# A change to a kernel

A Trainium2 kernel in raw Bass. Each change is traced through the code before it is run; then its result is given, and at the end why.

## The inputs

From the reference program:

~~~python
D_MODEL = 1024
BATCH = 1
SEQ = 512
DEPTH = 1
DEC_BATCH = 8
DEC_SEQ = 1
PAST_LEN = 256
PAGE_SIZE = 128
SSD_EXPAND = 2
D_INNER = SSD_EXPAND * D_MODEL
SSD_HEAD_DIM = 64
SSD_HEADS = D_INNER // SSD_HEAD_DIM
SSD_GROUPS = 4
SSD_HPG = SSD_HEADS // SSD_GROUPS
SSD_STATE = 128
SSD_CONV = 4
SSD_CONV_DIM = D_INNER + 2 * SSD_GROUPS * SSD_STATE
SSD_CHUNK = 128
NSA_HEADS = 16
NSA_KV_HEADS = 4
NSA_GQ = NSA_HEADS // NSA_KV_HEADS
NSA_HEAD_DIM = 64
CMP_LEN = 32
CMP_STRIDE = 16
CMP_RATIO = CMP_LEN // CMP_STRIDE
CMP_HIDDEN = 2 * NSA_HEAD_DIM
SEL_BLOCK = 64
SEL_TOPN = 16
SEL_FORCE = 1.0e4
WINDOW = 512
QUERY_BLOCK = 128
MEM_TOKENS = 256
MEM_HEADS = 4
MEM_HEAD_DIM = 256
D_FF = 2816
FFN_CONV = 3
ROPE_THETA = 10000.0
EPS = 1e-6
N_BRANCH = 3
IN_SIZES = (D_INNER, SSD_CONV_DIM, SSD_HEADS, NSA_HEADS * NSA_HEAD_DIM,
            6 * NSA_KV_HEADS * NSA_HEAD_DIM, 3 * NSA_HEADS, MEM_HEADS * MEM_HEAD_DIM,
            N_BRANCH * D_MODEL)
D_IN_PROJ = sum(IN_SIZES)
~~~

The reference program's inputs, by name, type and shape:

~~~text
x_prompt: float32 [1, 512, 1024]
x_sample: float32 [8, 1, 1024]
cache_nsa_cmp_k: float32 [1, 20, 128, 4, 64]
cache_nsa_cmp_v: float32 [1, 20, 128, 4, 64]
cache_nsa_sel_k: float32 [1, 20, 128, 4, 64]
cache_nsa_sel_v: float32 [1, 20, 128, 4, 64]
state_nsa_win_k: float32 [1, 8, 256, 4, 64]
state_nsa_win_v: float32 [1, 8, 256, 4, 64]
state_ssd_conv: float32 [1, 8, 3, 3072]
state_ssd: float32 [1, 8, 32, 64, 128]
cache_mem_k: float32 [1, 8, 256, 4, 256]
cache_mem_v: float32 [1, 8, 256, 4, 256]
state_ffn_conv: float32 [1, 8, 2, 5632]
page_table: int32 [8, 2]
mem_prompt: float32 [1, 256, 1024]
norm_mix: float32 [1, 1024]
w_in: float32 [1, 1024, 11856]
b_merge: float32 [1, 3, 1024]
ssd_conv_w: float32 [1, 4, 3072]
ssd_conv_b: float32 [1, 3072]
ssd_dt_bias: float32 [1, 32]
ssd_a_log: float32 [1, 32]
ssd_d: float32 [1, 32]
ssd_norm: float32 [1, 2048]
w_ssd_o: float32 [1, 2048, 1024]
nsa_q_norm: float32 [1, 64]
nsa_k_norm: float32 [1, 3, 64]
cmp_k_pe: float32 [1, 32, 64]
cmp_k_w1: float32 [1, 2048, 128]
cmp_k_w2: float32 [1, 128, 64]
cmp_v_pe: float32 [1, 32, 64]
cmp_v_w1: float32 [1, 2048, 128]
cmp_v_w2: float32 [1, 128, 64]
w_nsa_o: float32 [1, 1024, 1024]
mem_norm: float32 [1, 1024]
w_mem_kv: float32 [1, 1024, 2048]
mem_q_norm: float32 [1, 256]
mem_k_norm: float32 [1, 256]
w_mem_o: float32 [1, 1024, 1024]
w_out: float32 [1, 1024, 1024]
norm_ffn: float32 [1, 1024]
w_up: float32 [1, 1024, 5632]
ffn_conv_w: float32 [1, 3, 5632]
ffn_conv_b: float32 [1, 5632]
w_down: float32 [1, 2816, 1024]
~~~

## The kernel

This version passes the check below. Parts that the changes do not touch are left out, as marked.

~~~python
from contextlib import ExitStack
import numpy as np
import concourse.bass as bass
from concourse import mybir
F32 = mybir.dt.float32
F32R = mybir.dt.float32r
BF16 = mybir.dt.bfloat16
I32 = mybir.dt.int32
ACT = mybir.ActivationFunctionType
ALU = mybir.AluOpType
AX_X = mybir.AxisListType.X
P = 128
D_MODEL = 1024
SEQ = 512
DEC = 8
COLS = SEQ + DEC
PAST = 256
PAGE = 128
PAGES = PAST // PAGE
KC = D_MODEL // P
TT = SEQ // P
D_INNER = 2048
DI = D_INNER // P
SSD_HEADS = 32
GROUPS = 4
HPG = SSD_HEADS // GROUPS
# ... lines 27 to 29 left out
XBC = (D_INNER + 2 * GROUPS * STATE) // P
HEADS = 16
KV = 4
GQ = HEADS // KV
HD = 64
CMP_LEN = 32
CMP_STRIDE = 16
NCP = SEQ // CMP_STRIDE - 1
NCS = PAST // CMP_STRIDE - 1
MEM = 256
MEM_HEADS = 4
D_FF = 2816
FC = D_FF // P
FCONV = 3
# ... lines 44 to 46 left out
ROWS = DEC * HEADS
PROMPT = slice(0, SEQ)
SAMPLE = slice(SEQ, COLS)
class Order:
    def __init__(self, eng, sem):
        self.eng, self.sem, self.base, self.n = eng, sem, 0, 0
# ... lines 53 to 63 left out
class Stage:
    taken = []
    def __init__(self, nc, ctx):
        self.nc, self.ctx = nc, ctx
    def sb(self, name, shape, dt=F32):
        return self.ctx.enter_context(self.nc.sbuf_tensor(name, shape, dt))
    def here(self):
        return -(-self.nc.sbuf_base // 32) * 32
    def over(self, name, shape, dt, offset):
        return self.nc.alloc_sbuf_tensor_at(name, shape, dt, offset=offset)
    def ps(self, name, shape):
        return self.ctx.enter_context(self.nc.psum_tensor(name, shape, F32))
    def sem(self, name):
        sem = self.nc.alloc_semaphore(name)
        Stage.taken.append(sem)
        return sem
    @staticmethod
    def hold(semaphores):
        for sem in semaphores:
            Stage.taken.remove(sem)
    @staticmethod
    def retire_semaphores(nc):
        nc.clear_and_free_semaphores(Stage.taken)
        Stage.taken.clear()
        nc.all_engine_barrier()
# ... lines 89 to 96 left out
class SplitWeights:
    def __init__(self, s, name, w_dram, raw=None, rings_of=None):
        self.w, self.kin, self.tiles = w_dram, w_dram.shape[2], w_dram.shape[0]
# ... lines 100 to 109 left out
        self.begun = False
# ... lines 111 to 121 left out
        self.begun = True
# ... lines 123 to 136 left out
        self.begun = True
        self.load(sp)
        self.begun = False
# ... lines 140 to 167 left out
    def write_ahead(self, act, i, u, last):
        for b in range(u * self.per, (u + 1) * self.per):
# ... lines 170 to 175 stand in the diff
    def write_low_of(self, pool, i, u):
        pool.wait_ge(self.high, i * 2 + (u + 1))
        pool.tensor_tensor(self.ring[:, u, 1], self.raw[:, u], self.ring[:, u, 0].bitcast(F32),
                           ALU.subtract).then_inc(self.low, 1)
# ... lines 180 to 190 left out
    def multiply_pair(self, pe, out, x, parts, ready):
        for k in range(KC):
            pe.wait_ge(ready, k + 1)
# ... lines 194 to 235 left out
def norm_columns(nc, name, src, src_dram, dst, gain, ones, eps, chunks, parts, width, following):
    with ExitStack() as ctx:
# ... lines 238 to 283 left out
        def _(dve):
# ... lines 285 to 289 left out
            for k in range(chunks):
# ... lines 291 to 294 left out
                if k:
# ... lines 296 to 302 stand in the diff
    turns = (2 + DI + XBC) // 2
    assert Z_FIRST + 2 * rounds == DI and lead + SIX * rounds == 2 * turns
    with ExitStack() as ctx:
        s = Stage(nc, ctx)
# ... lines 307 to 309 left out
        pp = s.ps("ssd_pp", [P, 2, 2, 512])
# ... lines 311 to 317 stand in the diff
        x_landed = [s.sem(f"nx_landed{n}") for n in range(PIECES)]
        first_landed, rest_landed = s.sem("consts_first"), s.sem("consts_rest")
        squared, summed, logged, scaled, normed, high, low = (s.sem("nx_" + v) for v in (
            "squared", "summed", "logged", "scaled", "normed", "high", "low"))
        state_landed, evacuated, convolved = s.sem("ssd_state_landed"), s.sem("ssd_evacuated"), s.sem("ssd_convolved")
        dve_order, stored, silu_done = s.sem("ssd_dve"), s.sem("ssd_stored"), s.sem("ssd_silu_done")
        block = ctx.enter_context(nc.Block())
        @block.sync
        def _(sp):
            sp.dma_start(tiles_of_c[0][:], d["consts_first"]).then_inc(first_landed, 16)
# ... lines 328 to 332 left out
            steps.load(sp)
            sp.dma_start(conv_s[:], d["ssd_state_conv"]).then_inc(state_landed, 16)
# ... lines 335 to 347 stand in the diff
                with pe.Fori(first, stop) as i:
# ... lines 349 to 358 left out
            pe.wait_ge(rest_landed, 16)
# ... lines 360 to 365 left out
        def _(act):
            act.dma_start(tiles_of_c[1][:], d["consts_rest"]).then_inc(rest_landed, 16)
# ... lines 368 to 384 left out
            act.wait_ge(rest_landed, 16)
# ... lines 386 to 430 left out
        def _(dve):
# ... lines 432 to 449 left out
            dve.wait_ge(rest_landed, 16)
# ... lines 451 to 454 left out
            def convolve(t, b, q):
# ... lines 456 to 469 left out
                dve.tensor_copy(at(tails, t), pad[:, b, SEQ:SEQ + CONV - 1]).then_inc(convolved, 1)
# ... lines 471 to 476 left out
                o.leave(rounds)
# ... lines 478 to 483 stand in the diff
        self.d, self.c, self.dt_raw, self.dxs = d, c, dt_raw, dxs
        self.ec, self.wend, self.cdec, self.log_dt_cum, self.dtr = ec, wend, cdec, log_dt_cum, dtr
# ... lines 486 to 496 left out
        self.dve_order, self.act_order, self.pe_order, self.ready, self.exped, self.expand_landed, self.rows_stored = (
            s.sem("dt_" + n) for n in ("dve", "act", "pe", "ready", "exped", "expand_landed", "rows_stored"))
# ... lines 499 to 501 left out
    def dve_all(self, dve):
        H = SSD_HEADS
        c, dt_raw, dxs, both, dtar, dts, dta = self.c, self.dt_raw, self.dxs, self.both, self.dtar, self.dts, self.dta
        t, ab, e, sq, p, a, cum, dend = (self.t, self.ab, self.e, self.sq, self.p, self.a, self.cum, self.dend)
        wend, log_dt_cum, dtr, cumt = self.wend, self.log_dt_cum, self.dtr, self.cumt
        act_order, pe_order, ready, exped = self.act_order, self.pe_order, self.ready, self.exped
# ... lines 508 to 538 left out
        dve.tensor_copy(cumt[:], pct[0:H, :]).then_inc(ready, 1)
        dve.wait_ge(exped, 1)
# ... lines 541 to 549 left out
    def act_c(self, act):
        act.wait_ge(self.ready, 1)
        act.activation(self.both[:, 1, :], self.dta[:, SAMPLE], ACT.Exp).then_inc(self.act_order, 1)
    def act_d(self, act):
        act.wait_ge(self.ready, 3)
# ... lines 555 to 557 left out
        act.activation(self.log_dt_cum[:], self.log_dt_cum[:], ACT.Ln).then_inc(self.exped, 1)
        act.dma_start(self.d["cum_rows"].rearrange("k (h i) -> h k i", h=SSD_HEADS),
                      self.cumt[:].rearrange("h (k i) -> h k i", k=TT)).then_inc(self.rows_stored, 16)
    def pe_rows(self, pe):
        H = SSD_HEADS
        pe.wait_ge(self.ready, 1)
# ... lines 564 to 567 left out
    def pe_sums(self, pe):
        tri, ones = self.c["tri"], self.c["ones"]
        pe.wait_ge(self.ready, 2)
        rows = self.dtar[:]
# ... lines 572 to 578 left out
        pe.wait_ge(self.expand_landed, 16)
        for k in range(DI):
# ... lines 581 to 587 stand in the diff
    G2 = GROUPS // 2
    STEPS = GROUPS * TT
    AHEAD = 4
    OUT = 2
    PAIRS = HC // OUT
# ... lines 593 to 599 stand in the diff
        y = s.over("sc_y", [P, HPG, HEAD_P], F32, y_at)
        yx = s.sb("sc_yx", [P, 2, XC, P])
        state = s.sb("sc_state", [P, GROUPS, W])
# ... lines 603 to 609 stand in the diff
        pcb = s.ps("sc_pcb", [P, 4, P])
        px = s.ps("sc_px", [P, HPG, HEAD_P])
        pyd = s.ps("sc_pyd", [P, HPG, HEAD_P])
        pyo = s.ps("sc_pyo", [P, HPG, HEAD_P])
        pst = s.ps("sc_pst", [P, HPG, HEAD_P])
# ... lines 615 to 622 stand in the diff
            "turned", "weighed_d", "gained", "gated", "dve"))
# ... lines 624 to 632 stand in the diff
        def of_state(name, v):
            g, k, _ = where(v)
            h0 = (k % 2) * HC
            return d[name][g * 2 + k // 2, :, h0:h0 + HC, :]
        @block.sync
# ... lines 638 to 647 stand in the diff
                    sp.wait_ge(mixed_up, v + 1)
                    load_rows(v + AHEAD)
                if v + AHEAD == STEPS:
                    sp.wait_ge(conv_stored, 32)
# ... lines 652 to 654 left out
                sp.dma_start(of_state("out_s_ssd", v), ring[:, v % TT]).then_inc(stored[v % TT], 16)
                if v + TT < STEPS:
                    sp.wait_ge(stored[v % TT], 16 * (v // TT + 1))
                    sp.dma_start(ring[:, v % TT], of_state("ssd_state", v + TT)).then_inc(landed[v % TT], 16)
            sp.wait_ge(state_done, STEPS)
            sp.dma_start(d["out_p_ssd"], state[:]).then_inc(prompt_stored, 16)
            for k in range(TT):
                sp.wait_ge(stored[k], 16 * GROUPS)
            sp.wait_ge(prompt_stored, 16)
        @block.gpsimd
# ... lines 665 to 671 stand in the diff
                col = SEQ + g * 2 + k // 2
                for n in range(2):
                    first = DI + n * GROUPS + (k % 2) * G2
                    ins = pool.tensor_tensor(diag[:, v % 2, n], c["ident"][:].unsqueeze(1).broadcast_to([P, G2, P]),
                                             xbct[:, first:first + G2, col:col + 1].broadcast_to([P, G2, P]), ALU.mult)
                ins.then_inc(diag_ready, 1)
            def gate(v):
                g, k, pos = where(v)
# ... lines 680 to 682 left out
            def scale(v):
                g, k, _ = where(v)
                pool.wait_ge(carried, v + 1)
                if k:
                    pool.wait_ge(state_done, v)
                    st = state[:, g].rearrange("p (a b) -> p a b", a=HPG)
                    pool.tensor_tensor(st, st, cdec[:, k, g * HPG:(g + 1) * HPG].unsqueeze(2).broadcast_to(
                        [P, HPG, HEAD_P]), ALU.mult).then_inc(scaled, 1)
            def mix(v):
                pool.wait_ge(taken, v + 1)
# ... lines 693 to 703 stand in the diff
                if v:
                    gate(v - 1)
# ... lines 706 to 713 stand in the diff
                if v + 2 < STEPS:
                    hide_future(v + 2)
                    pool.wait_ge(on_rows, v + 1)
                    diagonals(v + 2)
            gate(STEPS - 1)
        @block.tensor
        def _(pe):
            def front(v):
                g, k, pos = where(v)
                b, cc = xbct[:, DI + g, pos], xbct[:, DI + GROUPS + g, pos]
                if v:
                    pe.wait_ge(ready, v)
# ... lines 726 to 730 left out
                mm.then_inc(fronted, 1)
# ... lines 732 to 745 left out
            for v in range(STEPS):
                g, k, pos = where(v)
# ... lines 748 to 752 left out
                pe.wait_ge(ready, v + 1)
# ... lines 754 to 761 left out
                pe.wait_ge(mixed_up, v + 1)
# ... lines 763 to 769 left out
        def _(act):
            act.preload_act_table(ACT.Exp)
            def times_d(v):
                g, k, pos = where(v)
                if v >= 2:
                    act.wait_ge(gated, v - 1)
                for j in range(XC):
                    ins = act.activation(yx[:, v % 2, j, :], xbct[:, g * XC + j, pos], ACT.Copy,
                                         scale=c["ssd_d"][:, g * XC + j:g * XC + j + 1])
                ins.then_inc(weighed_d, 1)
            def decays(v):
# ... lines 781 to 787 stand in the diff
                g, k, _ = where(v)
                act.wait_ge(fronted, v + 1)
                if v >= 2:
                    act.wait_ge(multiplied, v - 1)
                act.copy(br[:, v % 2], pcb[:, 0:2, :])
                act.copy(xt[:, v % 2], px[:]).then_inc(taken, 1)
            def outers(v):
                g, k, _ = where(v)
                act.wait_ge(on_rows, v + 1)
                for n in range(HC):
                    q = v * PAIRS + n // OUT
                    if n % OUT == 0 and q >= 2:
                        act.wait_ge(stepped, q - 1)
                    ch = (k % 2) * HC + n
                    ins = act.activation(xb[:, q % 2, n % OUT, :], pbs[:, 0, n // (HC // G2)], ACT.Copy,
                                         scale=xdt_s[:, ch, g * 2 + k // 2:g * 2 + k // 2 + 1])
# ... lines 804 to 812 stand in the diff
                    decays(v + 1)
                times_d(v)
                if v + 1 < STEPS:
# ... lines 816 to 822 stand in the diff
            o = Order(dve, dve_order)
            def of_heads(t, v):
                g, k, _ = where(v)
                return t[:, k, g * HPG:(g + 1) * HPG].unsqueeze(2).broadcast_to([P, HPG, HEAD_P])
            def weigh(v):
                dve.wait_ge(taken, v + 1)
                dve.tensor_tensor(xend[:, v % 2], px[:], of_heads(wend, v), ALU.mult).then_inc(ready, 1)
# ... lines 830 to 853 left out
            def add_dx(v):
                dve.wait_ge(turned, v + 1)
                dve.wait_ge(weighed_d, v + 1)
                dve.tensor_tensor(yx[:, v % 2], yx[:, v % 2], pt, ALU.add).then_inc(gained, 1)
            def take_in(v):
# ... lines 859 to 861 left out
                if k:
                    o(dve.tensor_tensor(y[:], pyo[:], of_heads(ec, v), ALU.mult))
                    o.settle()
                    dve.tensor_tensor(y[:], y[:], pyd[:], ALU.add).then_inc(y_done, 1)
                    dve.wait_ge(scaled, g * (TT - 1) + k)
                    dve.tensor_tensor(st, st, pst[:], ALU.add).then_inc(state_done, 1)
                else:
# ... lines 869 to 879 stand in the diff
                    add_dx(v - 1)
                    read_state(v)
                    if v + 1 < STEPS:
# ... lines 883 to 897 stand in the diff
        sq = s.sb("ms_sq", [P, 2, COLS])
# ... lines 899 to 904 left out
        gained, high, low, gated, evacuated, weighed = (s.sem("ms_" + x) for x in (
            "gained", "src_high", "src_low", "gated", "evacuated", "weighed"))
        w.begun = True
        block = ctx.enter_context(nc.Block())
        @block.sync
        def _(sp):
            w.load(sp)
            for b in range(2):
                sp.wait_ge(w.low, w.total - 1 + b)
                following.load_piece(sp, 0, b)
# ... lines 915 to 922 stand in the diff
                if t >= 2:
                    pe.wait_ge(gated, t - 1)
                w.multiply(pe, t // 2, t % 2, lambda m: pg[:, t % 2, m, 0:HALF], h, 0, HALF_PARTS)
            pe.wait_ge(summed, DI)
# ... lines 927 to 930 left out
            pe.wait_ge(low, DI)
# ... lines 932 to 938 left out
        def _(act):
            act.preload_act_table(ACT.Sigmoid)
            def square(k):
                if k >= 3:
                    act.wait_ge(summed, k - 1)
                act.activation(sq[:, k % 2, :] if k else acc[:], zt[:, k, :], ACT.Square).then_inc(squared, 1)
            def take_high(k):
# ... lines 946 to 952 stand in the diff
                w.write_ahead(act, t // 2, t % 2, False)
                w.finished(act, t // 2, t % 2)
                act.activation(halves(mixed[:, t, :]), pg[:, t % 2, :, 0:HALF], ACT.Sigmoid,
                               bias=c["b_merge"][:, t:t + 1]).then_inc(gated, 1)
            take_high(DI - 1)
# ... lines 958 to 968 left out
        def _(dve):
            dve.memset(r[0:1, 0:1], 0.0).then_inc(evacuated, 2)
            dve.memset(r[0:1, 1:2], 0.0).then_inc(summed, 1)
            def take_low(k):
                dve.wait_ge(high, k + 1)
                dve.tensor_tensor(split[:, 1, k, :], zt[:, k, :], split[:, 0, k, :].bitcast(F32), ALU.subtract).then_inc(
                    low, 1)
            for k in range(DI):
                dve.wait_ge(squared, k + 1)
                dve.tensor_scalar(zt[:, k, :], zt[:, k, :], c["ssd_norm"][:, k:k + 1], None, ALU.mult).then_inc(gained, 1)
                if k:
                    dve.wait_ge(summed, k)
                    dve.tensor_tensor(acc[:], acc[:], sq[:, k % 2, :], ALU.add).then_inc(summed, 1)
# ... lines 982 to 994 left out
NR = NQ + KV
CK, CV, SV = NR, NR + 2, NR + 4
CMP_P = KV * NCP
CMP_S = KV * DEC * NCS
QK_SCALE = HD ** -0.5
class CompressedPages:
    def __init__(self, s, d):
        self.d = d
        self.rows = s.sb("cp_rows", [P, 2, DEC * PAGES, KV, CMP_STRIDE // 2, PAGE // CMP_STRIDE])
# ... lines 1004 to 1008 left out
    def load(self, sp, n):
# ... lines 1010 to 1012 left out
        page = sp.value_load(self.table[0:1, n:n + 1], min_val=0, max_val=pools[0].shape[0] - 1)
# ... lines 1014 to 1020 stand in the diff
        r = s.sb("nq_r", [P, COLS])
        n = s.sb("nq_n", [P, 2, COLS])
        t2 = s.sb("nq_t2", [P, COLS])
        assert nc.sbuf_base <= end, (nc.sbuf_base, end)
# ... lines 1025 to 1027 left out
        evacuated, stored, squared, summed, logged, scaled, normed, turned = (s.sem("nq_" + x) for x in (
# ... lines 1029 to 1032 left out
        def turns(eng, turn):
# ... lines 1034 to 1037 left out
            with eng.Fori(NR // 2 + 1, w.tiles // 2 - 1) as i:
                turn(i, (), (), False)
            turn(w.tiles // 2 - 1, (), (), True)
# ... lines 1041 to 1046 stand in the diff
                if t - 2 < DEC * PAGES:
                    pages.load(sp, t - 2)
            sp.wait_ge(rotated, NR)
            sp.dma_start(d["out_k"], qk[:, NQ:NR, :]).then_inc(stored, 16)
# ... lines 1051 to 1073 left out
        def _(act):
# ... lines 1075 to 1077 left out
            def turn(i, norm, rotate, last):
                for u in range(2):
                    t = i * 2 + u
                    if u in norm:
                        act.wait_ge(evacuated, t + 2)
                        act.activation(sq[:], at(qk, t - 1), ACT.Square).then_inc(squared, 1)
                    w.write_ahead(act, i, u, last)
                    if u in norm:
# ... lines 1086 to 1088 left out
                        act.activation(halves(r[:]), pss[:, :, 0:HALF], ACT.Ln, scale=1.0 / HD,
                                       bias=c["eps"][:, 0:1]).then_inc(logged, 1)
# ... lines 1091 to 1099 stand in the diff
            dve.wait_ge(tables_landed, 16 * len(tables))
# ... lines 1101 to 1107 left out
            def rotate_tile(t, u):
                dve.wait_ge(normed, t + 1)
                dve.tensor_tensor(at(qk, t), n[:, u, :], c["cos"][:], ALU.mult).then_inc(times_cos, 1)
# ... lines 1111 to 1113 left out
                dve.tensor_tensor(at(qk, t), at(qk, t), t2[:], ALU.add).then_inc(rotated, 1)
# ... lines 1115 to 1126 left out
            for dst, first, stop in ((qk, NR // 2 + 1, SV // 2), (vt, SV // 2, w.tiles // 2)):
                with dve.Fori(first, stop) as i:
# ... lines 1129 to 1135 stand in the diff
    CHUNKS = PAST // CMP_STRIDE
# ... lines 1137 to 1139 left out
    with ExitStack() as ctx:
        s = Stage(nc, ctx)
# ... lines 1142 to 1148 stand in the diff
        n = s.sb("cm_n", [P, NP_ALL])
# ... lines 1150 to 1155 left out
        pa = s.ps("cm_pa", [P, 2, 512])
# ... lines 1157 to 1163 stand in the diff
        rows_done, rows_out, gates_done, gates_out, gates_laid = (s.sem("tr_" + x) for x in (
            "rows_done", "rows_out", "gates_done", "gates_out", "stored"))
        block = ctx.enter_context(nc.Block())
        parts = ((0, CMP_P), (CMP_P, NP_ALL))
        rows = [(slice(i * P, (i + 1) * P), P) for i in range(TT)] + [(SAMPLE, DEC)]
        def lanes(kind):
            return flat[:, kind, 0:LANES * STEP].rearrange("p (l x) -> p l x", l=LANES)
        def lay_rows(eng, kind, par):
            for kv in range(KV):
                src = qk[(kv % 2) * HD:(kv % 2 + 1) * HD, CK + 2 * kind + kv // 2, PROMPT].rearrange(
                    "p (n l two) -> p l n two", l=LANES, two=2)[:, :, :, par]
                ins = eng.tensor_copy(lanes(kind)[par * HD:(par + 1) * HD, :, kv * 32:(kv + 1) * 32], src)
# ... lines 1176 to 1185 stand in the diff
        def _(pool):
            pool.memset(flat[:, :, LANES * STEP:], 0.0).then_inc(turned[0], 1)
# ... lines 1188 to 1190 left out
        def _(pe):
# ... lines 1192 to 1200 left out
            for kind in range(2):
                pe.wait_ge(w_landed[kind], 16)
# ... lines 1203 to 1212 left out
                pe.wait_ge(pages.landed[kind], 16 * DEC * PAGES)
# ... lines 1214 to 1218 left out
            pe.wait_ge(w2_landed, 16)
            pe.wait_ge(hidden, 2)
            pe.wait_ge(rows_out, 1 + len(rows))
# ... lines 1222 to 1313 left out
def attend_prompt(nc, d, c, qk, vr, gates, kct, vcp, ot, kt_sel, vt, v_landed, following):
    PAIRS = KV // 2
    JOBS = [None] + [(i, (b,)) for i in (3, 2) for b in range(2)] + [(i, (0, 1)) for i in (1, 0)]
# ... lines 1317 to 1320 left out
    with ExitStack() as ctx:
# ... lines 1322 to 1334 left out
        copied, scored, shifted, exped = (s.sem("ap_" + x) for x in ("copied", "scored", "shifted", "exped"))
# ... lines 1336 to 1497 left out
        def _(dve):
# ... lines 1499 to 1551 left out
            def evacuate(g, ch, j, first=False):
# ... lines 1553 to 1556 left out
                rows, w = (slice(0, NCP), SEQ) if j == 0 else (slice(0, P), len(JOBS[j][1]) * width(j))
# ... lines 1558 to 1600 left out
        def _(act):
# ... lines 1602 to 1617 left out
            def evacuate(g, ch, j, first=False):
# ... lines 1619 to 1622 left out
                rows, w = (slice(0, NCP), SEQ) if j == 0 else (slice(0, P), len(JOBS[j][1]) * width(j))
# ... lines 1624 to 1641 left out
def merge_nsa(nc, d, c, w, qk, vr, gates_s, kct, vcs, ot, split, kt, vt, v_landed, h, mixed, mem, squares, mem_split,
# ... lines 1643 to 1647 left out
    with ExitStack() as ctx:
# ... lines 1649 to 1681 left out
        scored, shifted, exped, weighted, turned, taken, valued, summed, o_done, o_turned, dve_steps = (
            s.sem("as_" + x) for x in ("scored", "shifted", "exped", "weighted", "turned", "taken", "valued", "summed",
                                       "o_done", "o_turned", "dve"))
        gated, opened, multiplied, evacuated, high, low, o_placed = (s.sem("mn_" + x) for x in (
            "gated", "opened", "multiplied", "evacuated", "src_high", "src_low", "o_placed"))
# ... lines 1687 to 1691 left out
        def _(sp):
# ... lines 1693 to 1697 left out
            def values(n):
                part = slice(n * DEC // 2, (n + 1) * DEC // 2)
                sp.dma_start(vt[:, part], d["win_v"][:, part]).then_inc(vw_landed, 16)
# ... lines 1701 to 1719 left out
            for b in range(2):
                sp.wait_ge(w.low, w.total - 1 + b)
                following.load_piece(sp, 0, b)
        @block.gpsimd
        def _(pool):
# ... lines 1725 to 1732 stand in the diff
            def gates(t):
# ... lines 1734 to 1753 left out
            def values(b):
                pe.wait_ge(taken, b + 1)
# ... lines 1756 to 1765 left out
            pe.matmul(pcs[:, 0:CMP_S], q64, kct[0:HD, CMP_P:], start=True, stop=True).then_inc(cmp_scored, 1)
# ... lines 1767 to 1879 left out
        def _(dve):
            steps = Order(dve, dve_steps)
# ... lines 1882 to 1892 left out
            def weigh(b):
                dve.wait_ge(exped, b + 1)
                do(dve.reciprocal(st[:, 3:4], st[:, 2:3]))
                do(dve.tensor_tensor(st[:, 3:4], st[:, 3:4], gates_s[:, 1 + b:2 + b], ALU.mult))
                do(dve.tensor_scalar(wt, wt, st[:, 3:4], None, ALU.mult))
                dve.tensor_scalar(wn[:], c["own_seq"][:], wt[:, PAST:PAST + 1], None, ALU.mult).then_inc(weighted, 1)
# ... lines 1899 to 1975 left out
        following.begun = True
def project_mem(nc, d, c, h, mem, mk, mvt, mv, qm, w, ring, landed, following, spare):
    KB = MEM // P
    TILES = 3 * MC
    HEADS_K, JOBS = MEM_HEADS, 2 * MEM_HEADS
    FIRST_V = 2 * MC
    with ExitStack() as ctx:
# ... lines 1983 to 1989 left out
        evacuated, squared, gathered, summed, logged, scaled, normed = (s.sem("mp_" + x) for x in (
            "evacuated", "squared", "gathered", "summed", "logged", "scaled", "normed"))
        rows_done, rows_out, stored = s.sem("mp_rows"), s.sem("mp_rows_out"), s.sem("mp_stored")
# ... lines 1993 to 2009 left out
        def _(sp):
# ... lines 2011 to 2015 left out
            for q in range(MC + SLOTS, TILES):
# ... lines 2017 to 2019 left out
                if u == SLOTS:
                    sp.wait_ge(normed, HEADS_K)
                    sp.dma_start(d["out_mem_k"], mk).then_inc(stored, 16)
                piece(q)
            for b in range(2):
                sp.wait_ge(w.low, w.total - 1 + b)
                following.load_piece(sp, 0, b)
            sp.wait_ge(evacuated, TILES)
            sp.dma_start(d["out_mem_v"], mvt).then_inc(stored, 16)
# ... lines 2029 to 2036 stand in the diff
                pe.wait_ge(evacuated, FIRST_V + t + 1)
# ... lines 2038 to 2061 left out
        def _(act):
# ... lines 2063 to 2084 left out
            following.write_first_after(act, w)
        @block.vector
        def _(dve):
            def take_rows(t):
                dve.wait_ge(rows_done, t + 1)
                dve.tensor_copy(mv[:, :, t * P:(t + 1) * P], pv[:, t % 2, 0:KB, :]).then_inc(rows_out, 1)
            for q in range(TILES):
                _, dst, at_q, parts = shape(q)
                dve.wait_ge(w.used, q + 1)
                n, width = len(parts), parts[0].stop
                dve.tensor_copy(dst[:, at_q, :].rearrange("p (a n) -> p a n", a=n), pp[:, q % 2, 0:n, 0:width]).then_inc(
                    evacuated, 1)
                if q + 2 < TILES:
                    w.write_low_of(dve, (q + 2) // 2, q % 2)
# ... lines 2099 to 2107 left out
                if j is not None:
# ... lines 2109 to 2112 left out
                    dve.tensor_tensor(both[:, 0:width], sq[:, 0, 0:width], sq[:, 1, 0:width], ALU.add).then_inc(gathered, 1)
# ... lines 2114 to 2117 left out
        following.begun = True
def memory_branch(nc, d, c, h, om, both, mk, mv, qm, mixed, mixed_split, w, ring, landed, following, gate, spare):
    KB = MEM // P
    QUERIES = 2 * P
    JOBS = MEM_HEADS * TT // 2
    BEFORE = KC - 2
    with ExitStack() as ctx:
# ... lines 2125 to 2143 left out
        scored, shifted, exped, weighted, turned, taken, summed, written, dve_order = (s.sem("mb_" + x) for x in (
# ... lines 2145 to 2148 left out
        gated, opened, src_high, src_low, evacuated, mixed_high, mixed_low = (s.sem("mb_" + x) for x in (
            "gated", "opened", "src_high", "src_low", "evacuated", "mixed_high", "mixed_low"))
        block = ctx.enter_context(nc.Block())
        @block.gpsimd
        def _(pool):
            pool.memset(zeros, 0.0).then_inc(zeroed, 1)
# ... lines 2155 to 2162 stand in the diff
                sp.wait_ge(w.low, q - 1)
                w.load_piece(sp, q // 2, q % 2)
# ... lines 2165 to 2179 left out
        def _(pe):
            ident = c["ident"]
            def gates(t):
# ... lines 2183 to 2185 left out
            def scores(j):
                hd, i0 = j // 2, 2 * (j % 2)
                if j >= 2:
                    pe.wait_ge(exped, j - 1)
# ... lines 2190 to 2194 left out
            def turn_weights(j):
                pe.wait_ge(weighted, j + 1)
                if j:
                    pe.wait_ge(taken, j)
# ... lines 2199 to 2213 left out
            def sample(n):
                q, rows, dst = n % DEC, qd if n < DEC else wd, sample_scores if n < DEC else sample_values
# ... lines 2216 to 2330 left out
        def _(dve):
# ... lines 2332 to 2340 left out
            def weigh(j):
                u = j % 2
                dve.wait_ge(exped, j + 1)
                o(dve.reciprocal(den[:, u], den[:, u]))
                o.settle()
                dve.tensor_tensor(wj[:, u], wj[:, u], den[:, u].unsqueeze(2).broadcast_to([P, 2, MEM]),
                                  ALU.mult).then_inc(weighted, 1)
# ... lines 2348 to 2396 left out
        following.begun = True
def finish_layer(nc, d, c, h, x, split, act_t, w_out, w_up, w_down, spare, end):
    with ExitStack() as ctx:
# ... lines 2400 to 2408 left out
        tails = s.sb("up_tails", [P, FC, 2, FCONV - 1])
        conv_s = s.sb("up_conv_s", [P, FC, 2, DEC * FCONV])
# ... lines 2411 to 2418 left out
        evacuated, convolved, silued, dve_order, state_landed, stored, made, out_high, out_low = (
# ... lines 2420 to 2662 left out
NSA_CONSTANTS = {
# ... lines 2664 to 2674 left out
def build_layer(nc, d):
    both = (PROMPT, SAMPLE)
    Stage.taken.clear()
    with ExitStack() as whole:
        top = Stage(nc, whole)
        c, tiles_of_c = {}, []
# ... lines 2681 to 2684 left out
        mixed, gates_raw = top.sb("mixed", [P, KC, COLS]), top.sb("gates_raw", [3 * HEADS, COLS])
        chunk = 4 * KC * P
        ring_at = (nc.sbuf_usable_end - 6 * chunk) // 32 * 32
        shared = Ring(top.over("mm_raw", [P, 2, KC, P], F32, ring_at + 4 * chunk),
                     top.over("mm_ring", [P, 2, 2, KC, P], F32R, ring_at))
        with ExitStack() as ctx:
            s = Stage(nc, ctx)
            w_ssd_merge, w_qk = (SplitWeights(s, n, d[x], rings_of=shared) for n, x in (("ms", "w_ssd_merge"), ("nq", "w_qk")))
            zt, r = s.sb("zt", [P, DI, COLS]), s.sb("zr", [P, COLS])
            with ExitStack() as inner:
                s = Stage(nc, inner)
                xbct = s.sb("xbct", [P, XBC, COLS])
# ... lines 2697 to 2702 stand in the diff
                    "ec", "wend", "cdec", "log_dt_cum", "dtr"))
                dxs = s.sb("dxs", [P, DI, 2, DEC])
                with ExitStack() as rings:
# ... lines 2706 to 2713 stand in the diff
            ot = s.sb("ot", [P, KC, COLS])
            with ExitStack() as inner:
                s = Stage(nc, inner)
                nsa = {n: s.sb("c_" + n, shape) for n, shape in NSA_CONSTANTS.items()}
                qk_at = s.here()
                qk = s.sb("qk", [P, SV, COLS])
                vr = s.sb("vr", [P, TT + 1, 2 * KV * HD])
                gates, gates_s = s.sb("gates", [P, TT, 3 * HEADS]), s.sb("gates_s", [ROWS, 3])
                kct, vcp, vcs = s.sb("kct", [P, CMP_P + CMP_S]), s.sb("vcp", [P, KV, HD]), s.sb("vcs", [P, KV, HD])
                c.update(nsa)
# ... lines 2724 to 2731 stand in the diff
                kt_sel = s.sb("kt_sel", [P, 2, DEC, PAST + 1])
                vt_at = s.here()
                vt, v_landed = s.sb("as_vt", [P, DEC, PAGES, KV * HD]), s.sem("as_v_landed")
# ... lines 2735 to 2744 left out
            with ExitStack() as branch:
# ... lines 2746 to 2756 left out
                spare = s.sb("mem_spare", [P, 2 * KC * MEM])
# ... lines 2758 to 2769 left out
def tiles(w):
# ... lines 2771 to 2785 left out
def constants():
    f = np.float32
    i = np.arange(P)
    pos = np.concatenate([np.arange(SEQ), np.full(DEC, PAST)]).astype(f)
# ... lines 2790 to 2800 left out
    end = np.arange(NCP) * CMP_STRIDE + CMP_LEN - 1
# ... lines 2802 to 2855 left out
        "w_qk": tiles(np.concatenate([wq, sk, wk, ck, cv, sv, wv], axis=1)),
# ... lines 2857 to 2915 left out
def build_program(nc, arrays):
# ... lines 2917 to 2921 left out
    d["cum_rows"] = nc.dram_tensor("cum_rows", [TT, SSD_HEADS * P], F32, kind="Internal").ap()
# ... lines 2923 to 2931 left out
~~~

## The check

Each version is built for the chip and then run in the instruction-level simulator with its race detector on. The run must end, and the outputs must be finite and agree with the reference within bounds. A version can fail by a data race, a semaphore race, a deadlock, NaN or inf, wrong values, a read of memory that it has not written, or a refusal by the build. The simulator fills memory that was never written with NaN and refuses most reads of bytes that still belong to an earlier tile.

## Change 1, to the kernel above

~~~diff
--- before.py
+++ after.py
@@ -170,6 +170,8 @@
             if not last or b + 2 < 2 * self.per:
                 self.write_high(act, i, b + 2)
     def write_low(self, pool):
+        if self.begun:
+            self.write_low_of(pool, 0, 1)
         with pool.Fori(1 if self.begun else 0, self.total // 2) as i:
             for u in range(2):
                 self.write_low_of(pool, i, u)
@@ -296,7 +298,7 @@
                     split(k - 1)
             split(chunks - 1)
         following.begin(block)
-def project_ssd(nc, d, c, tiles_of_c, h, zt, xbct, tails, conv_s, dt_raw, gates_raw, w, results, scratch, end):
+def project_ssd(nc, d, c, tiles_of_c, h, zt, xbct, tails, conv_s, dt_raw, gates_raw, w, results, scratch, seg, rows_landed, masked):
     Z_FIRST, X_FIRST, SIX = 6, 4, 6
     rounds = (XBC - X_FIRST) // 4
     lead = 2 + Z_FIRST + X_FIRST
@@ -311,7 +313,6 @@
         total = s.ps("nx_total", [P, 2, 512])
         x, sq, n2 = xbct[:, 0:KC, :], acc, pad[:, :, CONV - 1:]
         r = s.sb("nx_r", [P, COLS])
-        assert nc.sbuf_base <= end, (nc.sbuf_base, end)
         PIECES = 4
         QUARTER = KC // PIECES
         steps = StepSizes(s, d, c, dt_raw, *results, scratch, total[0:2 * SSD_HEADS, 0, :], total[:, 1, :])
@@ -335,13 +336,22 @@
             w.begun = True
             w.load(sp)
             w.begun = False
+            sp.wait_ge(steps.rows_stored, 16)
+            for v in range(FIRST_ROWS):
+                sp.dma_start(seg[:, TT // 2 + v].rearrange("p a b -> p (a b)"),
+                             d["cum_rows"][v:v + 1, 0:HPG * P].broadcast_to([P, HPG * P])).then_inc(rows_landed[v], 16)
             sp.wait_ge(convolved, 2 + XBC)
             sp.dma_start(d["out_p_conv"], tails[:]).then_inc(stored, 16)
             sp.dma_start(d["out_s_conv"], conv_s[:]).then_inc(stored, 16)
-            sp.wait_ge(steps.rows_stored, 16)
         @block.gpsimd
         def _(pool):
             w.write_low(pool)
+            pool.wait_ge(rest_landed, 16)
+            for v in range(FIRST_ROWS):
+                at_v = seg[:, TT // 2 + v]
+                pool.wait_ge(rows_landed[v], 16)
+                pool.tensor_tensor(at_v, at_v, c["ssd_mask"][:].unsqueeze(1).broadcast_to([P, HPG, P]),
+                                   ALU.add).then_inc(masked, 1)
         @block.tensor
         def _(pe):
             def some(first, stop):
@@ -478,6 +488,7 @@
     return stored
 LOG1P_TERMS = 7
 TINY = 2.0e-38
+FIRST_ROWS = 2
 class StepSizes:
     def __init__(self, s, d, c, dt_raw, ec, wend, cdec, log_dt_cum, dtr, dxs, scratch, pct, pex):
         H = SSD_HEADS
@@ -581,7 +592,7 @@
             mm = pe.matmul(self.pex[:, k * 2 * DEC:(k + 1) * 2 * DEC], self.expand[:, k * P:(k + 1) * P],
                            self.both[:].rearrange("p a b -> p (a b)"), start=True, stop=True)
         mm.then_inc(self.pe_order, 1)
-def scan(nc, d, c, xbct, zt, dxs, ec, wend, cdec, log_dt_cum, scratch, y_at, ring_at, following, conv_stored):
+def scan(nc, d, c, xbct, zt, dxs, ec, wend, cdec, log_dt_cum, scratch, y_at, seg, ring_at, following, conv_stored, rows_landed, masked, spare):
     W = HPG * HEAD_P
     XC = W // P
     HC = DI // 2
@@ -593,7 +604,6 @@
     with ExitStack() as ctx:
         s = Stage(nc, ctx)
         br = s.sb("sc_br", [P, 2, 2, P])
-        seg = s.over("sc_seg", [P, AHEAD, HPG, P], F32, ring_at)
         m = s.sb("sc_m", [P, 2, HPG, P])
         xt = s.sb("sc_xt", [P, 2, HPG, HEAD_P])
         xend = s.sb("sc_xend", [P, 2, HPG, HEAD_P])
@@ -603,7 +613,7 @@
         diag = s.sb("sc_diag", [P, 2, 2, G2, STATE])
         hc = s.sb("sc_hc", [P, HC, STATE])
         xdt_s = s.sb("sc_xdt_s", [P, DI, DEC])
-        y_s = s.sb("sc_y_s", [P, DEC, DI])
+        y_s, xd = s.sb("sc_y_s", [P, DEC, DI]), spare[:, 0:DI * DEC].rearrange("p (k s) -> p k s", k=DI)
         assert nc.sbuf_base <= ring_at, (nc.sbuf_base, ring_at)
         ring = scratch[:].rearrange("p a b -> p (a b)")[:, 0:TT * HC * STATE].rearrange(
             "p (u k n) -> p u k n", u=TT, k=HC)
@@ -615,8 +625,8 @@
         pbs = s.ps("sc_pbs", [P, 2, G2, STATE])
         xb = s.ps("sc_xb", [P, 2, 4, STATE])
         pt = pyd[:].rearrange("p a b -> p (a b)").rearrange("p (j n) -> p j n", j=XC)
-        masked, exped, fronted, taken, ready, mixed_up = (s.sem("sc_" + x) for x in (
-            "masked", "exped", "fronted", "taken", "ready", "mixed_up"))
+        exped, fronted, taken, ready, mixed_up = (s.sem("sc_" + x) for x in (
+            "exped", "fronted", "taken", "ready", "mixed_up"))
         carried, multiplied, scaled, y_done, state_done = (s.sem("sc_" + x) for x in (
             "carried", "multiplied", "scaled", "y_done", "state_done"))
         turned, weighed_d, gained, gated, dve_order = (s.sem("sc_" + x) for x in (
@@ -624,9 +634,10 @@
         diag_ready, on_rows, outer, stepped, read_out = (s.sem("sc_" + x) for x in (
             "diag_ready", "on_rows", "outer", "stepped", "read_out"))
         landed, stored = [s.sem(f"sc_landed{u}") for u in range(TT)], [s.sem(f"sc_stored{u}") for u in range(TT)]
-        rows_landed = [s.sem(f"sc_rows_landed{u}") for u in range(AHEAD)]
         sample_x, prompt_stored = s.sem("sc_sample_x"), s.sem("sc_prompt_stored")
         block = ctx.enter_context(nc.Block())
+        def slot_of(v):
+            return (v + AHEAD // 2) % AHEAD
         def where(v):
             g, k = divmod(v, TT)
             return g, k, slice(k * P, (k + 1) * P)
@@ -638,10 +649,11 @@
         def _(sp):
             def load_rows(v):
                 g, k, _ = where(v)
-                sp.dma_start(seg[:, v % AHEAD].rearrange("p a b -> p (a b)"),
+                sp.dma_start(seg[:, slot_of(v)].rearrange("p a b -> p (a b)"),
                              d["cum_rows"][k:k + 1, g * HPG * P:(g + 1) * HPG * P].broadcast_to([P, HPG * P])).then_inc(rows_landed[v % AHEAD], 16)
             for v in range(TT):
-                load_rows(v)
+                if v >= FIRST_ROWS:
+                    load_rows(v)
                 sp.dma_start(ring[:, v], of_state("ssd_state", v)).then_inc(landed[v], 16)
             for v in range(STEPS):
                 if v + AHEAD < STEPS:
@@ -665,7 +677,7 @@
         def _(pool):
             def hide_future(v):
                 pool.wait_ge(rows_landed[v % AHEAD], 16 * (v // AHEAD + 1))
-                pool.tensor_tensor(seg[:, v % AHEAD], seg[:, v % AHEAD],
+                pool.tensor_tensor(seg[:, slot_of(v)], seg[:, slot_of(v)],
                                    c["ssd_mask"][:].unsqueeze(1).broadcast_to([P, HPG, P]), ALU.add).then_inc(masked, 1)
             def diagonals(v):
                 g, k, _ = where(v)
@@ -693,11 +705,9 @@
                 pool.wait_ge(exped, v + 1)
                 if v >= 2:
                     pool.wait_ge(multiplied, v - 1)
-                pool.tensor_tensor(m[:, v % 2], seg[:, v % AHEAD], br[:, v % 2, 0, :].unsqueeze(1).broadcast_to(
+                pool.tensor_tensor(m[:, v % 2], seg[:, slot_of(v)], br[:, v % 2, 0, :].unsqueeze(1).broadcast_to(
                     [P, HPG, P]), ALU.mult).then_inc(mixed_up, 1)
             diagonals(0)
-            hide_future(0)
-            hide_future(1)
             diagonals(1)
             mix(0)
             for v in range(STEPS):
@@ -706,8 +716,6 @@
                 scale(v)
                 if v + 1 < STEPS:
                     mix(v + 1)
-                else:
-                    following.write_low_of(pool, 0, 1)
                 if v + 2 == STEPS:
                     pool.wait_ge(mixed_up, STEPS)
                     following.write_low_of(pool, 0, 0)
@@ -781,7 +789,7 @@
                 g, k, _ = where(v)
                 act.wait_ge(masked, v + 1)
                 for e in range(HPG):
-                    at_e = seg[:, v % AHEAD, e, :]
+                    at_e = seg[:, slot_of(v), e, :]
                     ins = act.activation(at_e, at_e, ACT.Exp, bias=log_dt_cum[:, k, g * HPG + e:g * HPG + e + 1])
                 ins.then_inc(exped, 1)
             def take_front(v):
@@ -804,9 +812,9 @@
                     if n % OUT == OUT - 1:
                         ins.then_inc(outer, 1)
             act.wait_ge(sample_x, 1)
-            outers(0)
             take_front(0)
             decays(0)
+            outers(0)
             for v in range(STEPS):
                 if v + 1 < STEPS:
                     take_front(v + 1)
@@ -816,7 +824,7 @@
                     outers(v + 1)
                 if v + 2 >= STEPS:
                     b = v + 2 - STEPS
-                    act.wait_ge(mixed_up, STEPS - AHEAD + 2 * b + 1)
+                    act.wait_ge(mixed_up, (STEPS - 1, STEPS - AHEAD + 1)[b])
                     following.write_high(act, 0, b)
         @block.vector
         def _(dve):
@@ -869,11 +877,13 @@
                     dve.tensor_copy(y[:], pyd[:]).then_inc(y_done, 1)
                     dve.tensor_copy(st, pst[:]).then_inc(state_done, 1)
             dve.tensor_tensor(xdt_s[:], xbct[:, 0:DI, SAMPLE], dxs[:, :, 0, :], ALU.mult).then_inc(sample_x, 1)
+            dve.tensor_tensor(xd[:], xbct[:, 0:DI, SAMPLE],
+                              c["ssd_d"][:].unsqueeze(2).broadcast_to([P, DI, DEC]), ALU.mult).then_inc(sample_x, 1)
             for v in range(STEPS):
                 if v == 0:
+                    weigh(0)
                     step(0)
                     read_state(0)
-                    weigh(0)
                     weigh(1)
                 else:
                     step(v)
@@ -883,15 +893,15 @@
                         weigh(v + 1)
                 take_in(v)
             add_dx(STEPS - 1)
-            dve.tensor_tensor(xdt_s[:], xbct[:, 0:DI, SAMPLE],
-                              c["ssd_d"][:].unsqueeze(2).broadcast_to([P, DI, DEC]), ALU.mult).then_inc(sample_x, 1)
             dve.wait_ge(sample_x, 2)
-            dve.tensor_tensor(xdt_s[:], xdt_s[:], y_s[:].rearrange("p s k -> p k s"), ALU.add).then_inc(sample_x, 1)
+            dve.tensor_tensor(xd[:], xd[:], y_s[:].rearrange("p s k -> p k s"), ALU.add).then_inc(sample_x, 1)
             dve.wait_ge(sample_x, 3)
-            dve.tensor_tensor(zt[:, :, SAMPLE], zt[:, :, SAMPLE], xdt_s[:], ALU.mult)
+            dve.tensor_tensor(zt[:, :, SAMPLE], zt[:, :, SAMPLE], xd[:], ALU.mult)
 def merge_ssd(nc, d, c, zt, r, h, mixed, w, following):
     GATES = KC // 2
     PER = DI // KC
+    SHARES = (3, 2, 3, 2, 3, 2, 1, 0)
+    assert len(SHARES) == KC and sum(SHARES) == DI
     with ExitStack() as ctx:
         s = Stage(nc, ctx)
         split = s.sb("ms_split", [P, 2, DI, COLS], F32R)
@@ -915,8 +925,7 @@
         @block.gpsimd
         def _(pool):
             w.write_low(pool)
-            for b in range(2):
-                following.write_low_of(pool, 0, b)
+            following.write_low_of(pool, 0, 0)
         @block.tensor
         def _(pe):
             for t in range(KC):
@@ -946,7 +955,7 @@
                 act.wait_ge(gained, k + 1)
                 act.copy(split[:, 0, k, :], zt[:, k, :]).then_inc(high, 1)
             for t in range(KC):
-                for k in (2 * t, 2 * t + 1):
+                for k in range(sum(SHARES[:t]), sum(SHARES[:t + 1])):
                     square(k)
                     if k:
                         take_high(k - 1)
@@ -1014,7 +1023,7 @@
         for kind, pool in enumerate(pools):
             sp.dma_start(self.rows[:, kind, n], pool[bass.ds(page, 1)].rearrange("a p k l n -> (a p) k l n")
                          ).then_inc(self.landed[kind], 16)
-def project_nsa(nc, d, c, h, qk, vt, tables, pages, w, end):
+def project_nsa(nc, d, c, h, qk, vt, tables, pages, w, end, pos, laid):
     with ExitStack() as ctx:
         s = Stage(nc, ctx)
         sq = s.sb("nq_sq", [P, COLS])
@@ -1041,6 +1050,7 @@
         @block.sync
         def _(sp):
             pages.load_table(sp)
+            sp.dma_start(pos[:], d["cmp_pe"]).then_inc(laid, 16)
             for t in range(2, w.tiles):
                 sp.wait_ge(w.low, t - 1)
                 w.load_piece(sp, t // 2, t % 2)
@@ -1091,9 +1101,6 @@
                         act.wait_ge(logged, t)
                         act.activation(r[:], r[:], ACT.Exp, scale=-0.5).then_inc(scaled, 1)
             turns(act, turn)
-            act.wait_ge(evacuated, 2 + w.tiles)
-            act.dma_start(d["out_cmp"], qk[:, CK:CK + 4, :]).then_inc(stored, 16)
-            act.dma_start(d["out_v"], vt[:]).then_inc(stored, 16)
         @block.vector
         def _(dve):
             dve.memset(t2[0:1, 0:1], 0.0).then_inc(evacuated, 2)
@@ -1129,7 +1136,7 @@
                     for u in range(2):
                         evacuate(i, u, dst, (i - (first if dst is vt else 0)) * 2 + u)
     return stored
-def compress_rows(nc, d, c, qk, kct, vcp, vcs, vt, gates_raw, vr, gates, gates_s, pages, scratch, rows_stored):
+def compress_rows(nc, d, c, qk, kct, vcp, vcs, vt, gates_raw, vr, gates, gates_s, pages, scratch, rows_stored, pos, laid):
     LANES = CMP_STRIDE // 2
     STEP = KV * (SEQ // CMP_STRIDE) + 2
     ROW = LANES * STEP + SEQ // CMP_STRIDE
@@ -1142,7 +1149,6 @@
         flat = scratch[:].rearrange("p a b -> p (a b)")[:, 0:2 * ROW].rearrange("p (k n) -> p k n", k=2)
         w1 = s.sb("cm_w1", [P, 2, 2 * LANES, P])
         w2 = s.sb("cm_w2", [P, 2, 2 * HD])
-        pos = s.sb("cm_pos", [P, 2, 2 * LANES])
         pb = s.sb("cm_pb", [P, 2])
         hid = [s.sb("cm_hid" + x, [P, NP_ALL]) for x in "kv"]
         r = s.sb("cm_r", [P, NP_ALL])
@@ -1157,7 +1163,7 @@
         pv = s.ps("cm_pv", [P, 2, KV, HD])
         php = [x[:, 0:PW] for x in (php0, pv[:].rearrange("p a k n -> p (a k n)"))]
         pg = pv[:].rearrange("p a k n -> p (a k n)")[:, 0:(TT + 1) * G].rearrange("p (i g) -> p i g", g=G)
-        w_landed, w2_landed, laid = [s.sem(f"cm_w_landed{u}") for u in range(2)], s.sem("cm_w2_landed"), s.sem("cm_laid")
+        w_landed, w2_landed = [s.sem(f"cm_w_landed{u}") for u in range(2)], s.sem("cm_w2_landed")
         turned = [s.sem(f"cm_turned{u}") for u in range(2)]
         summed, moved, joined, hidden = (s.sem("cm_" + x) for x in ("summed", "moved", "joined", "hidden"))
         products, act_order, dve_order = s.sem("cm_products"), s.sem("cm_act"), s.sem("cm_dve")
@@ -1176,10 +1182,11 @@
             ins.then_inc(turned[par], 1)
         @block.sync
         def _(sp):
-            sp.dma_start(pos[:], d["cmp_pe"]).then_inc(laid, 16)
             for kind in range(2):
                 sp.dma_start(w1[:, kind], d["cmp_w1"][:, kind]).then_inc(w_landed[kind], 16)
             sp.dma_start(w2[:], d["cmp_w2"]).then_inc(w2_landed, 16)
+            sp.dma_start(d["out_cmp"], qk[:, CK:CK + 4, :]).then_inc(rows_stored, 16)
+            sp.dma_start(d["out_v"], vt[:]).then_inc(rows_stored, 16)
             sp.wait_ge(gates_laid, 32)
             sp.wait_ge(rows_stored, 48)
         @block.gpsimd
@@ -1725,8 +1732,7 @@
             pool.memset(pd[:], 0.0).then_inc(zeroed, 1)
             pool.memset(qd, 0.0).then_inc(zeroed, 1)
             w.write_low(pool)
-            for b in range(2):
-                following.write_low_of(pool, 0, b)
+            following.write_low_of(pool, 0, 0)
         @block.tensor
         def _(pe):
             ident = c["ident"]
@@ -2029,8 +2035,7 @@
             sp.wait_ge(stored, 32)
         @block.gpsimd
         def _(pool):
-            for b in range(2):
-                following.write_low_of(pool, 0, b)
+            following.write_low_of(pool, 0, 0)
         @block.tensor
         def _(pe):
             def rows(t):
@@ -2155,8 +2160,7 @@
             pool.memset(qd, 0.0).then_inc(zeroed, 1)
             pool.memset(wd, 0.0).then_inc(zeroed, 1)
             w.write_low(pool)
-            for b in range(2):
-                following.write_low_of(pool, 0, b)
+            following.write_low_of(pool, 0, 0)
         @block.sync
         def _(sp):
             def piece(q):
@@ -2697,6 +2701,8 @@
                 raw_at = ring_at + 4 * chunk
                 tails = s.over("ssd_tails", [P, XBC, CONV - 1], F32, raw_at)
                 conv_s = s.over("ssd_conv_s", [P, XBC, DEC, CONV], F32, raw_at + chunk)
+                seg = s.over("sc_seg", [P, TT, HPG, P], F32, ring_at)
+                rows_landed, masked = [s.sem(f"sc_rows_landed{u}") for u in range(TT)], s.sem("sc_masked")
                 dt_at = s.here()
                 dt_raw = s.sb("dt_raw", [SSD_HEADS, COLS])
                 ec, wend, cdec, log_dt_cum, dtr = (s.sb("t_" + n, [P, TT, SSD_HEADS]) for n in (
@@ -2706,8 +2712,8 @@
                     w = SplitWeights(Stage(nc, rings), "ssd", d["w_ssd"], raw=raw_slots(mixed))
                     stored = project_ssd(nc, d, c, tiles_of_c, h, zt, xbct, tails, conv_s, dt_raw, gates_raw, w,
                                 (ec, wend, cdec, log_dt_cum, dtr, dxs),
-                                mixed[0:SSD_HEADS].rearrange("p a b -> p (a b)")[:, D_INNER:2 * D_INNER], raw_at)
-                scan(nc, d, c, xbct, zt, dxs, ec, wend, cdec, log_dt_cum, mixed, dt_at, ring_at, w_ssd_merge, stored)
+                                mixed[0:SSD_HEADS].rearrange("p a b -> p (a b)")[:, D_INNER:2 * D_INNER], seg, rows_landed, masked)
+                scan(nc, d, c, xbct, zt, dxs, ec, wend, cdec, log_dt_cum, mixed, dt_at, seg, ring_at, w_ssd_merge, stored, rows_landed, masked, r)
             merge_ssd(nc, d, c, zt, r, h, mixed, w_ssd_merge, w_qk)
         with ExitStack() as ctx:
             s = Stage(nc, ctx)
@@ -2724,8 +2730,9 @@
                 with ExitStack() as rows:
                     vt = Stage(nc, rows).sb("vt", [P, 4, COLS])
                     pages = CompressedPages(Stage(nc, rows), d)
-                    stored = project_nsa(nc, d, c, h, qk, vt, nsa, pages, w_qk, ring_at)
-                    compress_rows(nc, d, c, qk, kct, vcp, vcs, vt, gates_raw, vr, gates, gates_s, pages, ot, stored)
+                    pos, laid = Stage(nc, rows).sb("cm_pos", [P, 2, CMP_STRIDE]), s.sem("cm_laid")
+                    stored = project_nsa(nc, d, c, h, qk, vt, nsa, pages, w_qk, ring_at, pos, laid)
+                    compress_rows(nc, d, c, qk, kct, vcp, vcs, vt, gates_raw, vr, gates, gates_s, pages, ot, stored, pos, laid)
                 Stage.retire_semaphores(nc)
                 s = Stage(nc, inner)
                 kt_at = s.here()
~~~

### Trace

1. Hunks in order.
- `write_low`: when `begun`, issues `write_low_of(pool, 0, 1)` before its loop.
- `project_ssd`: `end` and its assert go. SP loads two rows into `seg[:, 2]` and `seg[:, 3]`, and Pool adds the mask.
- `FIRST_ROWS = 2`.
- `scan`: `seg`, `rows_landed`, `masked` and `spare` come in, slots rotate through `slot_of`, and `xd` lies in `r`. The `hide_future(0)`/`(1)` calls and `following.write_low_of(pool, 0, 1)` go. ACT's thresholds, the `outers(0)` and `weigh(0)` order and the `sample_x` order change.
- `merge_ssd`: `SHARES`, and piece (0,0) only for the following matrix.
- `project_nsa`/`compress_rows`: `pos` and `laid` load earlier, and the `out_cmp` and `out_v` stores move to the next block.
- `merge_nsa`, `project_mem`, `memory_branch`: Pool writes only low piece (0,0) of `following`.
- `build_layer`: allocations and calls to match.

2. Row slots and bytes. `seg` is 4 x 8 x 128 x 4 = 16384 bytes at `ring_at`, exactly `mm_ring`. Its slots 0 to 3 are ring[0,high], ring[0,low], ring[1,high], ring[1,low]. `slot_of` gives v=0→2, 1→3, 2→0, 3→1, 12→2, 13→3, 14→0, 15→1. The preload uses `TT // 2 + v` = 2, 3, which agrees.

3. Row semaphores. `rows_landed[0]` and `[1]` reach 16 in `project_ssd`. SP's `if v >= FIRST_ROWS` loads rows 2 and 3 in `scan`. v=4 loads slot 2 after `mixed_up` 1, and `hide_future(4)` waits 32 on index 0. `masked` is 2 on entry, and ACT's `decays(0)` and `decays(1)` want 1 and 2. No `retire_semaphores` stands between the two calls. The counts agree.

4. DRAM order of the preload. SP has `sp.wait_ge(steps.rows_stored, 16)` before reading `cum_rows`. The Trainium skill's DMA page says that a dependent DMA must wait for the full completion count, and this line does so. Pool waits 16 on each row and on `rest_landed` before the mask add; both operands are SBUF fp32, legal for GpSimd.

5. Could the stage's own buffers lie over seg slots 2 and 3, now that the assert is gone? The old bound was `raw_at`, which permits a base above `ring_at`. The allocation sizes are left out, so the total cannot be formed. This stays an open risk.

6. Ring reuse at the end of `scan`, STEPS = 16. ACT at v=14 waits `mixed_up` 15, then writes ring[0,high], slot 0, last used by v=14. At v=15 it waits 13 and writes ring[1,high], slot 2, last used by v=12. Pool at v=14 has issued `mix(15)`, waits `mixed_up` 16 and writes ring[0,low], slot 1, last used by v=15. All three are covered by the waits.

7. `xd` and `sample_x`. Two products increment to 2 at the start. The late `dve.wait_ge(sample_x, 2)` covers `xd`, but does it cover `y_s`? The increment that it waits for no longer follows `read_state(15)`. After that, `take_in(15)` has k=3, so it issues `o(dve.tensor_tensor(y...))` and `o.settle()`, a completion wait on a later DVE instruction. The Vector page describes DVE as an in-order queue, so the `y_s` writes precede that completion. `r` is free during `scan` as far as printed.

8. `SHARES` sums to 3+2+3+2+3+2+1+0 = 16, with ranges 0-2, 3-4, 5-7, 8-9, 10-12, 13-14, 15, empty. Each `square(k)` for k ≥ 3 waits `summed` k-1, which DVE supplies from earlier squares without needing `gated`. The final `take_high(DI - 1)` remains. No cycle appears.

9. The moved stores. The removed ACT wait on `evacuated` is replaced by the block boundary before `compress_rows`. `rows_stored` collects 16 from `out_k` and 32 from the two stores, matching `sp.wait_ge(rows_stored, 48)`. `pos` is loaded before its reader's block on `laid`.

10. The low pieces. The stages changed here (`scan`, `merge_ssd`, `merge_nsa`, `project_mem`, `memory_branch`) each used to write low (0,0) and (0,1) of `following`; now each writes (0,0), and the next stage must supply (0,1). `merge_ssd`, `merge_nsa` and `memory_branch` call `w.write_low(pool)`, which supplies it when `begun` is set. `project_nsa`'s Pool body is left out.

11. Does `project_mem` supply it? Its whole Pool body is `following.write_low_of(pool, 0, 0)`, with no `w.write_low`. Its own lows are made by DVE: `if q + 2 < TILES: w.write_low_of(dve, (q + 2) // 2, q % 2)`. q=0 gives (1,0), piece 2; q=1 gives (1,1), piece 3; q=21 gives (11,1), piece 23, taking `TILES = 3 * MC` as 24. The DVE body is printed from `def _(dve)` to this call, and nothing there writes piece 1. The passing version needed exactly pieces 0 and 1 from the preceding stage, since 22 + 2 = 24. The preceding call is in left-out lines, but every printed writer of `following`'s piece (0,1) is cut, `merge_nsa`'s among them.

12. Count it. `w.low` enters `project_mem` at 1 instead of 2. Piece 2's low can raise it to 2, so a wait for tile 1 can pass with ring[1,low] still holding the earlier matrix's low part. Every later count is one behind. After all 22 DVE writes the semaphore stands at 1 + 22 = 23.

13. Who needs 24? SP has `for b in range(2): sp.wait_ge(w.low, w.total - 1 + b)`. For b=0 it wants 23, for b=1 it wants 24. No instruction is left to increment. SP stops before `following.load_piece(sp, 0, 1)`. If PE's left-out multiply waits low ≥ t+1, it sticks at the last tile too, but the SP wait alone suffices.

14. Could the stale low part fail first? It yields finite wrong sums, seen only when outputs are compared, and the run never ends. The bytes were written by the previous matrix, so they are not NaN.

15. Weighing. The missing low of piece (0,1) for `project_mem`'s weights is certain on every schedule and leaves SP waiting for a count that cannot arrive. The unseen space in step 5 could fail earlier as a race, but no printed line shows it. The forecast is a hang in `project_mem`.

Verdict before the run: it deadlocks (chance of passing: 5 in 100).

### Result

The version deadlocked.

~~~text
DeadlockException: Deadlock detected!
simulate(): machine quiescent with 45 timeline(s) still parked — deadlock:
  core 0 I-10618: parked on SemWait { wait: SyncWait { sync_type: semaphore, id: 109, ant_name: Some("mp_low"), wait_mode: sem_ge_imm, wait_value: Some(24), wait_reg: None }, receive_overhead_ns: 29 }
  core 0 I-10635:
~~~

## Trying a fix

Steps 11 to 13 found it: `mp_low` reaches 23, and the message's wait for 24 is one it can never satisfy. The message is cut and names no engine. DVE can write low piece (0,1) first; from Pool in `project_mem`, with no wait between, its increment would be unordered against DVE's piece 2.

~~~diff
--- before.py
+++ after.py
@@ -2094,4 +2094,5 @@
                 dve.wait_ge(rows_done, t + 1)
                 dve.tensor_copy(mv[:, :, t * P:(t + 1) * P], pv[:, t % 2, 0:KB, :]).then_inc(rows_out, 1)
+            w.write_low_of(dve, 0, 1)
             for q in range(TILES):
                 _, dst, at_q, parts = shape(q)
~~~

The count becomes 1 + 1 + 22 = 24, and piece 1's increment precedes piece 2's on the one engine that makes both. The new write waits only for `high` at 2, which the preceding stage likely supplies, so no cycle is expected. A left-out load of `raw` that relied on piece 1 being finished at entry could race with it. `finish_layer`, whose Pool body is left out, could lack the same piece. Both weigh less than the closed count. Chance of passing: 82 in 100.

The patched version passed the check.

The run confirms that the wait for 24 is met and that no race or wrong value shows in the build and simulator; the patched version was not run on a chip. The patch cures the fault and gives up no part of the change: piece (0,1) stays with the consuming stage. The forecast guessed at left-out lines for the `high` count, the load of `raw` and `finish_layer`; the passing run shows no fault there.

## Why change 1 failed

A wait for a count is met only if enough increments exist; the counts in the code decide this. The Trainium skill's page on debugging hangs lists unsatisfiable semaphore waits as a usual cause, so a chip would hang too (not run). Before the change, the preceding stage's loop over `b` wrote both first pieces, so `project_mem` needed no low write of its own for them.

The trace in hindsight. The trace's forecast was right, and steps 11 to 13 decided it. Step 7 rests on `Order`, whose `settle` is left out, and on reading in-order issue as completion. Steps 11 and 12 take `TILES` as 24 and infer which stage precedes; the count that the message asks for supports the former. Step 13's PE wait, and step 14's claim that the earlier matrix filled those bytes, are guesses from left-out lines. The space doubt of step 5 is settled for the build and simulator, since the patched version has the same allocations and passed. The early pass for tile 1 in step 12 has the same root, and the patch supplies that piece.

To carry over. When a change moves one piece of shared set-up from the preceding stage to the consuming stage, list every consumer, including one that writes its pieces through its own loop on another engine, and recount each semaphore total against its last wait.
